# A change to a kernel

A Trainium2 kernel in Tile. Each change is traced through the code before it is run; then its result is given, and at the end why.

## The inputs

From the reference program:

~~~python
D_MODEL = 1024
BATCH = 1
SEQ = 256
DEPTH = 2
DEC_BATCH = 1
DEC_SEQ = 1024
PAST_LEN = 256
GRID_W = 64
N_EVEN = (DEPTH + 1) // 2
N_ODD = DEPTH // 2
EPS = 1e-6
ROPE_BASE = 10000.0
NEG_INF = -1e30
Q_BLOCK = 128
A_HEADS = 16
A_KV_HEADS = 4
A_HEAD_DIM = 64
A_WIDTH = A_HEADS * A_HEAD_DIM
A_KV_WIDTH = A_KV_HEADS * A_HEAD_DIM
WINDOW = 128
BLOCK = 128
B_HEADS = 4
B_HEAD_DIM = 256
B_WIDTH = B_HEADS * B_HEAD_DIM
B_CHUNK = 64
B_CONV = 3
C_HEADS = 16
C_NOPE = 64
C_ROPE = 32
C_VDIM = 64
C_Q_RANK = 384
C_KV_RANK = 256
C_WIDTH = C_HEADS * C_VDIM
AB_SIZES = [A_WIDTH, A_KV_WIDTH, A_KV_WIDTH, A_WIDTH, B_WIDTH, B_WIDTH, B_WIDTH, B_WIDTH, B_WIDTH, 4 * B_HEADS]
AB_IN = sum(AB_SIZES)
AB_SPLITS = [sum(AB_SIZES[:i + 1]) for i in range(len(AB_SIZES) - 1)]
C_SIZES = [C_Q_RANK, C_KV_RANK, C_ROPE, C_WIDTH]
C_IN = sum(C_SIZES)
C_SPLITS = [sum(C_SIZES[:i + 1]) for i in range(len(C_SIZES) - 1)]
kernel_name = "hybrid_dit_swa_mlstm_mla_step"
F32 = jnp.float32
~~~

The reference program's inputs, by name, type and shape:

~~~text
x_prompt: float32 [1, 256, 1024]
x_sample: float32 [1, 1024, 1024]
cache_a_k: float32 [1, 1, 256, 4, 64]
cache_a_v: float32 [1, 1, 256, 4, 64]
state_b_mem: float32 [1, 1, 2, 4, 256, 256]
state_b_norm: float32 [1, 1, 2, 4, 256]
state_b_max: float32 [1, 1, 2, 4]
cache_c_kv: float32 [1, 1, 256, 256]
cache_c_krope: float32 [1, 1, 256, 32]
c: float32 [1, 1024]
c_ctx: float32 [1024]
norm_g: float32 [2, 1024]
w_mod: float32 [2, 1024, 3072]
b_mod: float32 [2, 3072]
w_in_ab: float32 [1, 1024, 7696]
sink_a: float32 [1, 16]
conv_b: float32 [1, 3, 2048]
gate_bias_b: float32 [1, 16]
norm_b: float32 [1, 1024]
w_out_ab: float32 [1, 2048, 1024]
w_in_c: float32 [1, 1024, 1696]
q_norm_c: float32 [1, 384]
w_qb_c: float32 [1, 384, 1536]
kv_norm_c: float32 [1, 256]
w_kvb_c: float32 [1, 256, 2048]
w_out_c: float32 [1, 1024, 1024]
final_norm: float32 [1024]
~~~

## The kernel

This version passes the check below. Parts that the changes do not touch are left out, as marked.

~~~python
import itertools
from contextlib import ExitStack
from functools import partial
import numpy as np
import concourse.bass as bass
import concourse.tile as tile
from concourse import mybir
F32 = mybir.dt.float32
F32R = mybir.dt.float32r
BF16 = mybir.dt.bfloat16
AF = mybir.ActivationFunctionType
ALU = mybir.AluOpType
# ... lines 13 to 15 left out
D = 1024
# ... lines 17 to 20 left out
NT = T // 128
KD = D // 128
# ... lines 23 to 27 left out
def _rope_tables(n_tok, width, grid_w=64, base=10000.0):
    half = width // 4
# ... lines 30 to 33 left out
    cos = np.zeros((width, n_tok), f32)
    sin = np.zeros((width, n_tok), f32)
# ... lines 36 to 43 left out
    reps = 128 // width
# ... lines 45 to 65 left out
class Kern:
    def __init__(self, tc, I, O, dbg):
        self.tc, self.nc, self.I, self.O, self.dbg = tc, tc.nc, I, O, dbg
        self.uid = 0
    def nm(self, s):
        self.uid += 1
        return f"{s}_{self.uid}"
    def mm(self, out, lhsT, rhs, start, stop):
        return self.nc.tensor.matmul(out, lhsT, rhs, start=start, stop=stop)
# ... lines 75 to 77 left out
    def t(self, pool, shape, dt, tag, bufs=None):
        return pool.tile(shape, dt, tag=tag, name=self.nm(tag), **({"bufs": bufs} if bufs else {}))
    def set_psum(self, **banks):
        for p in getattr(self, "psum", {}).values():
            p.release()
        self.psum = {k: self.tc.alloc_tile_pool(name=self.nm("ps" + k), bufs=n, space=PSUM, reuse_waits="tile")
                     for k, n in banks.items()}
# ... lines 85 to 96 left out
    def dma(self, out, in_):
        f = lambda a: a.bitcast(F32) if a.dtype == F32R else a
        self.nc.sync.dma_start(f(out), f(in_))
    def dma_act(self, out, in_):
        self.nc.scalar.dma_start(out, in_)
def body(tc, I, O, dbg=None, stop_at=None):
    K = Kern(tc, I, O, dbg)
    with ExitStack() as ctx:
        K.const = ctx.enter_context(tc.tile_pool(name="const", bufs=1))
        K.dram = ctx.enter_context(tc.tile_pool(name="dram", bufs=1, space=DRAM))
        K.left = lambda n: tc.alloc_tile_pool(name=n, bufs=1, side="left", reuse_waits="tile")
        K.right = lambda n: tc.alloc_tile_pool(name=n, bufs=1, side="right", reuse_waits="tile")
        K.set_psum(S=6, T=2)
# ... lines 110 to 113 left out
def pipelined(gens, ahead):
    waiting = []
    for g in gens:
        for use in g:
            waiting.append(use)
            if len(waiting) > ahead:
                waiting.pop(0)()
            yield
    for use in waiting:
        use()
def setup_consts(K):
    nc, c = K.nc, K.const
    small = c.tile([128, 6, 128], F32, tag="small", name="small")
    K.dma(small, K.I["k_small"].rearrange("p (a f) -> p a f", a=6))
    K.small = small
    K.ident = small[:, 0, :]
    K.mbf = c.tile([128, 3, 128], BF16, tag="mbf", name="mbf")
    nc.vector.tensor_copy(K.mbf[:, 0, :], small[:, 0, :])
    nc.vector.tensor_copy(K.mbf[:, 1:3, :], small[:, 4:6, :])
    unit = c.tile([128, 5], F32, tag="unit", name="unit")
    nc.vector.memset(unit, 0.0)
    nc.vector.memset(unit[:, 1:2], 1.0)
    K.vpad = unit[:, 1:5].rearrange("p (a e) -> p a e", a=2)
    K.sel = [unit[:, 1:3], unit[:, 0:2]]
    K.mhalf = c.tile([128, 1], F32, tag="mhalf", name="mhalf")
    nc.vector.memset(K.mhalf, -0.5)
def setup_cond(K, sp):
    nc, c = K.nc, K.const
    K.condT = c.tile([128, 16], F32, tag="condT", name="condT")
    crow = sp.tile([16, 128], F32, tag="crow", name="crow")
    cth = sp.tile([16, 128], F32, tag="cth", name="cth")
    K.dma(crow[0:8, :], K.I["c"].rearrange("a (k p) -> (a k) p", p=128))
    K.dma(crow[8:16, :], K.I["c_ctx"].rearrange("(k p) -> k p", p=128))
    nc.scalar.activation(cth, crow, AF.Tanh, scale=0.5)
    nc.vector.scalar_tensor_tensor(crow, cth, 1.0, crow, ALU.add, ALU.mult)
    ps = K.ps()
    K.tr(ps[:, 0:16], crow)
    nc.vector.tensor_copy(K.condT, ps[:, 0:16])
    grow = sp.tile([16, 128], F32, tag="grow", name="grow")
    K.dma(grow, K.I["norm_g"].rearrange("l (k p) -> (l k) p", p=128))
    K.gcol = c.tile([128, 16], F32, tag="gcol", name="gcol")
    ps = K.ps()
    K.tr(ps[:, 0:16], grow)
    nc.vector.tensor_copy(K.gcol, ps[:, 0:16])
    brow = sp.tile([16, 128], F32, tag="brow", name="brow")
    K.dma(brow, K.I["b_mod"][0, 0:2 * D].rearrange("(k p) -> k p", p=128))
    K.bcol = sp.tile([128, 16], F32, tag="bcol", name="bcol")
    ps = K.ps()
    K.tr(ps[:, 0:16], brow)
    nc.vector.tensor_copy(K.bcol[:, 0:8], ps[:, 0:8])
    nc.vector.tensor_scalar(K.bcol[:, 8:16], ps[:, 8:16], 1.0, None, ALU.add)
    K.modd = [K.t(K.dram, [2, 3 * D], F32, f"modd{l}") for l in range(2)]
    K.A = [None, None]
    K.Bm = [None, None]
def mod_load(K, pool, k):
    ws = []
    for i in range(2):
        w = K.t(pool, [128, KD, 128], F32, "wm", 4)
        f = slice(i * D + k * 128, i * D + (k + 1) * 128)
        K.dma(w, K.I["w_mod"][0, :, f].rearrange("(k p) f -> p k f", p=128))
        ws.append(w)
    return ws
def mod_start(K, pool, k, ws):
    nc, l, c = K.nc, 0, K.const
    if k == 0:
        K.A[l], K.Bm[l] = [c.tile([128, 2, 8], F32, tag=f"{n}{l}", name=f"{n}{l}") for n in "AB"]
    ps = K.ps()
    for i in range(2):
        for j in range(KD):
            K.mm(ps[0:2, i * 128:(i + 1) * 128], K.condT[:, j:16:8], ws[i][:, j, :], j == 0, j == KD - 1)
    rows = K.t(pool, [2, 256], F32, "mrow", 3)
    nc.scalar.mul(rows, ps[0:2, 0:256], 0.5)
    def columns():
        pc = K.ps()
        for i in range(2):
            K.tr(pc[:, 2 * i:2 * i + 2], rows[:, i * 128:(i + 1) * 128])
        nc.vector.tensor_scalar(K.Bm[l][:, :, k], pc[:, 0:2], K.bcol[:, k:k + 1], None, ALU.add)
        nc.vector.tensor_scalar(K.A[l][:, :, k], pc[:, 2:4], K.bcol[:, 8 + k:9 + k], K.gcol[:, k:k + 1],
                                ALU.add, ALU.mult)
    return columns
def mod_ab(K, l, mv):
    nc, c = K.nc, K.const
    A = c.tile([128, 2, 8], F32, tag=f"A{l}", name=f"A{l}")
    B = c.tile([128, 2, 8], F32, tag=f"B{l}", name=f"B{l}")
    for cd in range(2):
        nc.vector.tensor_copy(B[:, cd, :], mv[:, cd, 0, :])
# ... lines 200 to 243 stand in the diff
    def load(self):
        if self.w is None:
            self.w = load_w(self.K, self.wp, self.K.I[self.src][0], self.cols, *self.size)
    def run(self):
        yield from self.fn(self.w)
def weave(main, n, side, total, lag=0):
    spent = 0
    for i in range(n):
        next(main, None)
        while spent * n < (i + 1 - lag) * total:
            spent += next(side, total)
    for _ in side:
        pass
class Dense:
    def __init__(self, blocks):
        self.blocks, self.mods, self.t = blocks, iter(()), -8
    def run(self, *args):
        for _ in self.stream(*args):
            pass
    def stream(self, n, step=0):
        for _ in range(n):
            b = self.blocks.pop(0)
            b.load()
            if self.blocks:
                self.blocks[0].load()
            for cost in b.run():
                self.t += cost if step else 0
                while step and self.t >= step:
                    next(self.mods, None)
                    self.t -= step
                yield cost
def mod_cols(K, l, sp):
    nc = K.nc
    rows = K.t(sp, [32, 128], F32, "modrow", 1)
    for a in range(2):
        K.dma(rows[a * 16:(a + 1) * 16, :], K.modd[l][a, 0:2 * D].rearrange("(k p) -> k p", p=128))
    ps = K.psT()
    K.tr(ps[:, 0:32], rows)
    mc = K.t(sp, [128, 32], F32, "modc", 1)
    nc.vector.tensor_copy(mc, ps[:, 0:32])
    mod_ab(K, l, mc.rearrange("p (c a k) -> p c a k", c=2, a=2))
def gate_rows(K, p, l):
    return [gate_row(K, p, l, cd, f"gate{cd}") for cd in range(2)]
def gate_row(K, p, l, cd, tag="gate"):
    t = K.t(p, [128, D], F32, tag, 1)
    K.dma(t, K.modd[l][cd:cd + 1, 2 * D:3 * D].to_broadcast([128, D]))
    return t
def rstd_of(K, pool, ss, n, eps, tag):
    nc = K.nc
    w = ss.shape[1]
    r = K.t(pool, [128, w], F32, tag, 4)
    nc.vector.tensor_scalar(r, ss, 1.0 / n, eps, ALU.mult, ALU.add)
    nc.gpsimd.tensor_tensor(r, r, K.mhalf.to_broadcast([128, w]), ALU.pow)
    return r
def hT_chunk(K, l, ci, xs_tiles, tmp_pool):
    nc = K.nc
    tok0, N = CHUNKS[ci]
    cd = 0 if ci < 2 else 1
    A, B = K.A[l], K.Bm[l]
    for k in range(KD):
        ps = K.psT()
        for i, xs in enumerate(xs_tiles):
            K.tr(ps[:, i * 128:(i + 1) * 128], xs[:, k * 128:(k + 1) * 128])
        t = K.t(tmp_pool, [128, 512], F32, "hT_t", 2)
        nc.vector.tensor_scalar(t[:, 0:N], ps[:, 0:N], A[:, cd, k:k + 1], B[:, cd, k:k + 1], ALU.mult, ALU.add)
        hh = K.hTh[ci][:, k, :]
        hl = K.hTl[ci][:, k, :]
        nc.scalar.copy(hh, t[:, 0:N])
        (nc.gpsimd if k % 3 == 2 else nc.vector).tensor_sub(hl, t[:, 0:N], hh.bitcast(F32))
def xT_tile(K, x, xT):
    for a in range(0, KD, 4):
        ps = K.psT()
        for k in range(4):
            K.tr(ps[:, k * 128:(k + 1) * 128], x[:, (a + k) * 128:(a + k + 1) * 128])
        dst, src = xT[:, a:a + 4, :], ps.rearrange("p (k t) -> p k t", k=4)
        if a:
            K.nc.vector.tensor_copy(dst, src)
        else:
            K.nc.scalar.copy(dst, src)
def xT_mod(K, l, ci, k, t):
    nc = K.nc
    cd = 0 if ci < 2 else 1
    hh, hl = K.hTh[ci][:, k, :], K.hTl[ci][:, k, :]
    nc.vector.tensor_scalar(t, t, K.A[l][:, cd, k:k + 1], K.Bm[l][:, cd, k:k + 1], ALU.mult, ALU.add)
    nc.scalar.copy(hh, t)
    (nc.gpsimd if (k + ci) % 2 else nc.vector).tensor_sub(hl, t, hh.bitcast(F32))
def norm_x(K, pool, x, bufs=5):
    nc = K.nc
    xs = K.t(pool, [128, D], F32, "xs", bufs)
    ss = K.t(pool, [128, 1], F32, "xss", 4)
    nc.scalar.activation(xs, x, AF.Square, accum_out=ss)
    r = rstd_of(K, pool, ss, D, EPS, "xr")
# ... lines 336 to 343 left out
def load_w(K, wp, src, cols, bufs=8, width=256, kt=2):
    nc = K.nc
    F = sum(n for _, n in cols)
    out = []
    for a in range(0, KD, kt):
        wf = K.t(wp, [128, kt, width], F32, "wf", 2)[:, :, 0:F]
        wh = K.t(wp, [128, kt, width], F32R, "wh", bufs)[:, :, 0:F]
        wl = K.t(wp, [128, kt, width], F32R, "wl", bufs)[:, :, 0:F]
# ... lines 352 to 359 left out
def proj_T(K, w, fs, ci, M=128):
    N = CHUNKS[ci][1]
    ps = K.ps()
    out = ps[0:M, 0:N]
    for k in range(KD):
# ... lines 365 to 369 left out
        K.mm(out, b, h, False, k == KD - 1)
    return ps
def proj_N(K, w, fs, F, tt):
    ci, i = chunk_of(tt)
    s = slice(i * 128, (i + 1) * 128)
    ps = K.ps()
    out = ps[:, 0:F]
    for k in range(KD):
        wh, wl = w[k]
        h, l = K.hTh[ci][:, k, s], K.hTl[ci][:, k, s]
        a, b = wh[:, fs:fs + F], wl[:, fs:fs + F]
        K.mm(out, h, a, k == 0, False)
        K.mm(out, h, b, False, False)
        K.mm(out, l, a, False, k == KD - 1)
    return ps
ROT16 = [(i + 16) % 32 for i in range(32)]
ROT8 = [(i // 16) * 16 + (i % 16 + 8) % 16 for i in range(32)]
def rope(K, pool, ps, P, tok0, N, tab, rot, eng=None):
    nc = K.nc
    t = K.t(pool, [128, 512], F32, "rp_t", 2)
    s = K.t(pool, [128, 512], F32, "rp_s", 2)
    nc.vector.tensor_mul(t[0:P, 0:N], ps[0:P, 0:N], tab[0:P, 0, tok0:tok0 + N])
    nc.vector.stream_shuffle(s[0:P, 0:N], ps[0:P, 0:N], rot)
    nc.gpsimd.tensor_mul(s[0:P, 0:N], s[0:P, 0:N], tab[0:P, 1, tok0:tok0 + N])
    (eng or nc.vector).tensor_add(t[0:P, 0:N], t[0:P, 0:N], s[0:P, 0:N])
    return t
def split_out(K, pool, src, P, N, scale, dh, dl, eng=None):
    nc = K.nc
    src = src[0:P, 0:N]
    h = K.t(pool, [128, 512], F32R, "so_h", 2)[0:P, 0:N]
    l = K.t(pool, [128, 512], F32R, "so_l", 2)[0:P, 0:N]
    if scale is None:
        nc.scalar.copy(h, src)
        (eng or nc.vector).tensor_sub(l, src, h.bitcast(F32))
    else:
        nc.scalar.mul(h, src, scale)
        nc.vector.scalar_tensor_tensor(l, src, scale, h.bitcast(F32), ALU.mult, ALU.subtract)
    K.dma(dh, h)
    K.dma(dl, l)
def vsplit_out(K, pool, src, ng, dst):
    nc = K.nc
    t = K.t(pool, [128, 512], F32R, "so_h", 2)[:, 0:ng * 128].rearrange("p (g a d) -> p g a d", g=ng, a=2)
    s = src.rearrange("p (g d) -> p g d", g=ng)
    nc.scalar.copy(t[:, :, 0, :], s)
    nc.vector.tensor_sub(t[:, :, 1, :], s, t[:, :, 0, :].bitcast(F32))
    K.dma(dst, t)
def silu2_out(K, pool, ps, N, dst, tag="sz_th"):
    nc = K.nc
    th = K.t(pool, [128, 512], F32, tag, 2)[:, 0:N]
    nc.scalar.activation(th, ps[:, 0:N], AF.Tanh, scale=0.5)
    nc.vector.scalar_tensor_tensor(th, th, 1.0, ps[:, 0:N], ALU.add, ALU.mult)
    K.dma(dst, th if len(dst.shape) == 2 else th.rearrange("p (c t) -> p c t", t=128))
def layer_ab(K):
    nc, I = K.nc, K.I
    left, right = K.left, K.right
    d = K.d = {}
    dram = lambda shape, dt, n: K.t(K.dram, shape, dt, n)
    d["vhl"] = dram([12, 128, 4, 128], F32R, "vhl")
    d["kh"], d["kl"] = [[dram([128, 1536], F32R, f"k{s}{j}") for j in range(2)] for s in "hl"]
    d["qh"], d["ql"] = [[dram([256, T], F32R, f"q{s}{g}") for g in range(4)] for s in "hl"]
    d["sza"] = [dram([256, T], F32, f"sza{g}") for g in range(4)]
    d["aT"] = [dram([KD, 128, 128], F32, f"aT{t}") for t in range(NT)]
    d["bT"] = [dram([KD, 128, 128], F32, f"bT{t}") for t in range(NT)]
    d["in"] = [dram([NT, 128, 1028], F32, f"in{h}") for h in range(4)]
    d["st"] = [dram([NT, 128, 1024], F32, f"st{h}") for h in range(4)]
    d["sd"] = [dram([NT, 128, 256], F32R, f"sd{h}") for h in range(4)]
    d["g"] = dram([4, NT, 2, 3, 128], F32, "grow")
    K.hTh, K.hTl = [], []
    hp = right("hT0")
    for ci, (t0, N) in enumerate(CHUNKS):
        K.hTh.append(hp.tile([128, KD, N], F32R, tag=f"hh{ci}", name=f"hTh{ci}"))
        K.hTl.append(hp.tile([128, KD, N], F32R, tag=f"hl{ci}", name=f"hTl{ci}"))
    wp = K.wp = right("w0")
    sp = left("start")
    setup_cond(K, sp)
    def load_x(tt):
        x = K.t(sp, [128, D], F32, "xin", 6)
        K.dma(x, x_src(K, tt))
        ss = K.t(sp, [128, 1], F32, "xss", 4)
        jk = K.t(sp, [128, D], BF16, "xjk", 1)
        nc.scalar.activation(jk, x, AF.Square, accum_out=ss)
        r = rstd_of(K, sp, ss, D, EPS, "xr")
# ... lines 452 to 458 stand in the diff
    done, ready, late = [], [], []
    def start_x(tt):
        x = load_x(tt)
        ci, i = chunk_of(tt)
        def rest():
            xT_tile(K, x, xT[ci][:, :, i * 128:(i + 1) * 128])
            if i == CHUNKS[ci][1] // 128 - 1:
                ready.append(ci)
                for j in done:
                    xT_mod(K, 0, ci, j, xT[ci][:, j, :])
        return rest
    def start_mod(k):
        ws = mod_load(K, sp, k)
        fin = mod_start(K, sp, k, ws)
        def rest():
            fin()
            done.append(k)
            for ci in ready:
                xT_mod(K, 0, ci, k, xT[ci][:, k, :])
        return rest
    xs, ks = iter(range(NT)), iter(range(KD))
    for n, a in enumerate("mxmxmxmxmxmxmxmxxx"):
        late.append(start_x(next(xs)) if a == "x" else start_mod(next(ks)))
        if n == 12:
            blocks[0].load()
        if len(late) > 2:
            late.pop(0)()
    for f in late:
        f()
    sp.release()
    gp = left("gates")
    tp = right("bproj")
# ... lines 491 to 517 stand in the diff
    K.dma(rtab, I["k_ropea"].rearrange("p (a t) -> p a t", a=2))
    blocks.append(DenseBlock(K, wp, [(O_KA, 256)], partial(a_keys, K), 6, 272))
    for g in range(4):
        blocks += a_proj(K, wp, g)
    weave(ml[3].first(), 10, dense.stream(2), 60)
    weave(ml[3].second(), 10, dense.stream(2), 2*30)
    bp.release()
    K.set_psum(D=2, mm=1, V=1, T=2)
    ap = left("att")
    a_sinks(K, ap)
    attn = pipelined([a_attn(K, ap, g) for g in range(4)], 2)
    banks = itertools.cycle((partial(K.bank, "mm"), K.psT, K.psT))
    def beside(n):
        K.ps = lambda: next(banks)()
        for i, cost in enumerate(dense.stream(5)):
            if i == n:
                del K.ps
            yield cost
    weave(attn, 21, beside(6), 150, 0)
    tp.release()
    wp.release()
    hp.release()
    p = right("wo1")
    w = I["w_out_ab"][0]
    ks = [8, 9, 10, 11, 12, 13, 14, 15, 0, 1, 2, 3]
    wt = load_wout(K, p, w, ks)
    K.y1 = [K.t(K.dram, [128, D], F32, f"y1_{t}") for t in range(NT)]
    K.y2 = [K.t(K.dram, [128, D], F32, f"y2_{t}") for t in range(NT)]
    gate = gate_rows(K, p, 0)
    def first_part(tts):
        for tt in tts:
            srcs = [(d["bT"][tt], 0, 6), (d["bT"][tt], 6, 8, d["aT"][tt], 0, 4)]
            K.dma(K.y1[tt], out_tile(K, p, srcs, wt, gate[0 if tt < 8 else 1], x_src(K, tt), 6))
            yield 1
    weave(attn, 4 * NT + 1 - 21, first_part(range(9)), 9, 7)
    K.ps = lambda: next(banks)()
    for _ in first_part(range(9, NT)):
        pass
    p.release()
    ap.release()
    gp.release()
    del K.ps
    K.set_psum(S=5, T=3)
    p = left("wo2")
    wt = load_wout(K, p, w, range(4, 8))
    hp = K.hp1 = right("hT1")
    K.hTh, K.hTl = [], []
    for ci, (t0, N) in enumerate(CHUNKS):
        K.hTh.append(hp.tile([128, KD, N], F32R, tag=f"hh{ci}", name=f"h1Th{ci}"))
        K.hTl.append(hp.tile([128, KD, N], F32R, tag=f"hl{ci}", name=f"h1Tl{ci}"))
    wp = K.w1 = right("w1")
    sp = right("cst")
    K.cblocks = c_blocks(K)
    K.cblocks[0].load()
    xst = []
    for tt in range(NT):
        if tt in (0, 8):
            gate = gate_row(K, p, 0, tt // 8)
        y = out_tile(K, p, [(d["aT"][tt], 4, 8)], wt, gate, K.y1[tt], 4, xb=2)
        K.dma(K.y2[tt], y)
        xst.append(norm_x(K, sp, y, 4))
        ci, i = chunk_of(tt)
        if i == CHUNKS[ci][1] // 128 - 1:
            hT_chunk(K, 1, ci, xst, sp)
            xst = []
    sp.release()
    p.release()
def load_wout(K, p, src, ks):
    nc = K.nc
    stage = [K.t(p, [128, D], F32, "o_y", 2) for _ in range(2)]
    out = [[p.tile([128, D], F32R, tag=f"{t}{i}", name=K.nm(t)) for t in ("woh", "wol")] for i in range(len(ks))]
    for i, (k, (wh, wl)) in enumerate(zip(ks, out)):
        wf = stage.pop(0) if stage else K.t(p, [128, D], F32, "o_y", 2)
        K.dma(wf, src[k * 128:(k + 1) * 128, :])
        nc.scalar.copy(wh, wf)
        (nc.gpsimd if i % 3 else nc.vector).tensor_sub(wl, wf, wh.bitcast(F32))
    return out
def out_tile(K, p, srcs, wt, gate, res, nk, each=None, xb=1, fast=False):
    nc = K.nc
    x = K.t(p, [128, D], F32, "o_x", xb)
    K.dma(x, res)
    y = K.t(p, [128, D], F32, "o_y", 2)
    parts = []
    for src in srcs:
# ... lines 602 to 612 left out
        parts += [(ah[:, k, :], al[:, k, :]) for k in range(n)]
    last = len(parts) - 1
    for n in range(2):
        sl = slice(n * 512, (n + 1) * 512)
        ps = K.ps()
        for i, ((ah, al), (wh, wl)) in enumerate(zip(parts, wt)):
# ... lines 619 to 627 left out
    nc, I, d, tp = K.nc, K.I, K.d, K.tp
    for tt in range(NT):
        ps = proj_N(K, wt, 0, 272, tt)
# ... lines 631 to 643 left out
    nc, I, d, tp, rtab = K.nc, K.I, K.d, K.tp, K.rtab
# ... lines 645 to 668 left out
def a_sinks(K, ap):
    nc = K.nc
    K.sink = ap.tile([128, 16], F32, tag="sink", name="sink")
    K.dma(K.sink, K.I["sink_a"].to_broadcast([128, 16]))
# ... lines 673 to 689 left out
def a_attn(K, ap, g):
# ... lines 691 to 701 left out
    for b in range(NT):
# ... lines 703 to 719 left out
        for pr in range(2):
# ... lines 721 to 724 left out
            for hi in range(2):
                h = 4 * g + 2 * pr + hi
                S = K.t(K.psum["D"], [128, 1024], F32, "D")
# ... lines 728 to 746 left out
def a_use(K, ap, PP, VA, kbs, off, sz, g, b):
    nc, d = K.nc, K.d
    av = K.psV()
    for i, kb in enumerate(kbs):
# ... lines 751 to 763 left out
    nc.vector.scalar_tensor_tensor(o[0:64], avv[0:64, :, 0, :], 0.5, o[0:64], ALU.mult, ALU.add)
    nc.vector.scalar_tensor_tensor(o[64:128], avv[64:128, :, 1, :], 0.5, o[64:128], ALU.mult, ALU.add)
    nc.gpsimd.tensor_mul(sz, o, sz)
    K.dma(d["aT"][b][2 * g:2 * g + 2].rearrange("j p t -> p j t"), sz)
def gates(K, pp, gp, gt):
    nc, I = K.nc, K.I
    cw = gp.tile([48, 128], F32, tag="cwr", name="cwr")
    K.dma(cw, I["conv_b"][0].rearrange("j (k p) -> (j k) p", p=128))
    K.cw = pp.tile([128, 3, 16], F32, tag="cw", name="cw")
    ps = K.psT()
# ... lines 774 to 779 left out
    K.nb = pp.tile([128, 8], F32, tag="nb", name="nb")
    ps = K.psT()
# ... lines 782 to 784 left out
    K.dma(gb, I["gate_bias_b"].to_broadcast([128, 16]))
    nc.vector.tensor_add(gt, gt, gb.unsqueeze(1).to_broadcast([128, NT, 16]))
# ... lines 787 to 800 left out
    nc.vector.tensor_scalar(z, e, 2.0, None, ALU.add)
# ... lines 802 to 805 left out
    nc.vector.tensor_scalar(s, z2, co[8], co[7], ALU.mult, ALU.add)
    for i in range(6, -1, -1):
        nc.vector.tensor_mul(s, s, z2)
        nc.vector.tensor_scalar(s, s, co[i], None, ALU.add)
# ... lines 810 to 836 left out
    nc.vector.tensor_tensor_scan(B[f, :], rst[f, :], LF[f, :], 0.0, ALU.mult, ALU.add)
    nc.vector.tensor_tensor_scan(B[b, ::-1], rst[b, ::-1], LF[b, ::-1], 0.0, ALU.mult, ALU.add)
    for lo, hi, ini in ((0, TS, True), (TS, T, False)):
        for rows, rev in ((f, False), (b, True)):
# ... lines 841 to 843 left out
            nc.vector.tensor_tensor_scan(v[0], v[1], v[2], m0[rows, :] if ini else 0.0, ALU.add, ALU.max)
# ... lines 845 to 847 left out
    mp = gp.tile([36, NT], F32, tag="mp", name="mp")
    mn = gp.tile([36, NT], F32, tag="mn", name="mn")
    bl = gp.tile([36, NT], F32, tag="bl", name="bl")
    for X in (mp, mn, bl):
# ... lines 852 to 858 left out
    nc.vector.tensor_copy(mp[f, 1:8], mn[f, 0:7])
    nc.vector.tensor_copy(mp[f, 0:1], m0[f, :])
    nc.vector.tensor_copy(mp[f, 9:10], mn[f, 8:9])
    nc.vector.tensor_copy(mp[b, 0:7], mn[b, 1:8])
    nc.vector.tensor_copy(mp[b, 7:8], m0[b, :])
    nc.vector.tensor_copy(mp[b, 8:9], mn[b, 9:10])
# ... lines 865 to 868 left out
    bc = lambda X: X.unsqueeze(2).to_broadcast([36, NT, 128])
    r3 = lambda X: X.rearrange("p (c t) -> p c t", t=128)
    nc.vector.tensor_add(r3(wi), r3(u), bc(mp))
# ... lines 872 to 876 left out
    nc.vector.tensor_add(dl, dl, mp)
# ... lines 878 to 887 left out
    K.w0 = pp.tile([128, 2, 4, NT], F32, tag="w0b", name="w0b")
    for a in range(2):
        K.dma(K.w0[:, a], d["w0"][32 * a:32 * a + 4, :].rearrange("h c -> (h c)").unsqueeze(0)
                          .to_broadcast([128, 4 * NT]).rearrange("p (h c) -> p h c", h=4))
    yield
    K.cols = []
    for nm, src in (("cv", v), ("cws", ws), ("cem", M)):
        col = pp.tile([128, NT, 36], F32, tag=nm, name=nm)
        ps = K.psT()
# ... lines 897 to 900 left out
def b_proj(K, wp, tp, h):
    nc, d = K.nc, K.d
    def qk_block(qk, wt):
        for j in range(2):
# ... lines 905 to 915 left out
            for t0, n, o in ((0, TS, 1), (TS, TP, TS + 3)):
                xv = x[:, t0:t0 + n]
                nc.gpsimd.tensor_scalar(xv, pre[:, o:o + n], cw[:, 1:2], 1.0, ALU.mult, ALU.mult)
                nc.vector.scalar_tensor_tensor(xv, pre[:, o - 1:o - 1 + n], cw[:, 0:1], xv, ALU.mult, ALU.add)
                nc.vector.scalar_tensor_tensor(xv, pre[:, o + 1:o + 1 + n], cw[:, 2:3], xv, ALU.mult, ALU.add)
            nc.scalar.activation(th, x, AF.Tanh, scale=1.0 if qk == 0 else 16.0)
            nc.vector.scalar_tensor_tensor(x, th, 1.0, x, ALU.add, ALU.mult)
# ... lines 923 to 949 left out
def mlstm(K, bp, h):
    nc, I, d = K.nc, K.I, K.d
# ... lines 952 to 960 left out
    def prep(c, dr, kT, qT, um, km, sd):
# ... lines 962 to 972 left out
        nc.vector.tensor_mul(um, S[:, 0:128].unsqueeze(1).to_broadcast([128, 2, 128]), um)
        nc.scalar.copy(sd[:, :, 0, :], um)
        nc.vector.tensor_sub(sd[:, :, 1, :], um, sd[:, :, 0, :].bitcast(F32))
    def step(c, dr, sample, first, last, other, turn=False):
# ... lines 977 to 984 left out
        K.dma(g[:, i:], d["g"][h, c, dr, i:].unsqueeze(0).to_broadcast([128, 3 - i, 128]))
# ... lines 986 to 1010 left out
        zero = first and not sample
        K.mm(out, sl, vh, False, zero)
        key = (dr, sample)
        if first:
            st[key] = new_state(dr, sample)
        C = st[key]
        if not zero:
            qw = K.t(bp, [128, 2, 128], F32, "qw", 2)
            nc.gpsimd.tensor_mul(qw, qT, g[:, 2, :].unsqueeze(1).to_broadcast([128, 2, 128]))
# ... lines 1020 to 1031 left out
        if not (sample and last):
# ... lines 1033 to 1037 left out
            dC = [K.psS() for _ in range(2)]
# ... lines 1039 to 1043 left out
            for j in range(2):
                if zero:
                    nc.vector.tensor_copy(C[:, j, :], dC[j][:, 0:258])
                else:
                    nc.vector.scalar_tensor_tensor(C[:, j, :], C[:, j, :], K.w0[:, dr, h, c:c + 1], dC[j][:, 0:258],
                                                   ALU.mult, ALU.add)
# ... lines 1050 to 1060 left out
        nc.vector.scalar_tensor_tensor(hh, out[:, 0:256], r[:, 0:1], sf[:, 256:512], ALU.mult, ALU.add)
        nc.vector.scalar_tensor_tensor(hh, tho, 1.0, hh, ALU.add, ALU.mult)
# ... lines 1063 to 1073 left out
    def first():
        for i in range(4):
            step(i, 0, True, i == 0, False, True, i == 3)
            yield
            step(7 - i, 1, True, i == 0, False, True, i == 3)
            if i == 1:
                yield
                step(8, 0, False, True, False, True)
                yield
                step(9, 1, False, True, False, True)
            yield
    def second():
        for i in range(4, 8):
            step(i, 0, True, False, i == 7, False, i == 4)
            yield
            step(7 - i, 1, True, False, i == 7, False, i == 4)
            if i == 5:
                yield
                step(9, 0, False, False, True, False)
                yield
                step(8, 1, False, False, True, False)
                for dr in range(2):
                    C = st[(dr, False)]
                    K.dma(K.O["new_state_b_mem"][0, 0, dr, h].rearrange("(j p) e -> p j e", p=128), C[:, :, 0:256])
                    K.dma(K.O["new_state_b_norm"][0, 0, dr, h].rearrange("(j p e) -> p j e", p=128, e=1),
                          C[:, :, 256:257])
            yield
    return first, second
class Mlstm:
    def __init__(self, K, bp, h):
        self.first, self.second = mlstm(K, bp, h)
QSC = float((64 + 32) ** -0.5)
def c_blocks(K):
# ... lines 1107 to 1110 left out
    d["sz"] = [dram([128, T], F32, f"csz{j}") for j in range(8)]
    d["aT"] = [dram([KD, 128, 256], F32, f"caT{c}") for c in range(5)]
    def z_block(z, wt):
        for ci, (t0, N) in enumerate(CHUNKS):
            for j in range(2):
                ps = proj_T(K, wt, j * 128, ci)
                silu2_out(K, K.w1, ps, N, d["sz"][2 * z + j][:, t0:t0 + N])
                yield 5
    def u_block(b, wt):
        for ci, (t0, N) in enumerate(CHUNKS):
            for i in range(N // 128):
                tt = t0 // 128 + i
                ps = proj_N(K, wt, 0, 336, tt)
                K.nc.scalar.copy(K.u[tt][:, b * 336:b * 336 + 336], ps[:, 0:336])
                if b:
                    u_norm(K, tt)
                yield 4
            if b:
                k_rope(K, ci)
    block = lambda o, n, f: DenseBlock(K, K.w1, [(o, n)], f, 5, 336, src="w_in_c")
    z = [block(672 + 256 * i, 256, partial(z_block, i)) for i in range(4)]
    u = [block(336 * i, 336, partial(u_block, i)) for i in range(2)]
    return [z[0]] + u + z[1:]
def u_norm(K, tt):
    nc, u, p = K.nc, K.u[tt], K.cu
    ss = K.t(p, [128, 2], F32, "uss", 3)
    jk = K.t(p, [128, 384], F32, "ujk", 1)
    nc.scalar.activation(jk, u[:, 0:384], AF.Square, accum_out=ss[:, 0:1])
    nc.scalar.activation(jk[:, 0:256], u[:, 384:640], AF.Square, accum_out=ss[:, 1:2])
    r = K.t(p, [128, 2], F32, "ur", 3)
    nc.vector.tensor_scalar(r[:, 0:1], ss[:, 0:1], 1.0 / 384, EPS, ALU.mult, ALU.add)
    nc.vector.tensor_scalar(r[:, 1:2], ss[:, 1:2], 1.0 / 256, EPS, ALU.mult, ALU.add)
    nc.gpsimd.tensor_tensor(r, r, K.mhalf.to_broadcast([128, 2]), ALU.pow)
    nc.vector.tensor_scalar(u[:, 0:384], u[:, 0:384], r[:, 0:1], None, ALU.mult)
    nc.vector.tensor_scalar(u[:, 384:640], u[:, 384:640], r[:, 1:2], None, ALU.mult)
    if tt >= 8:
        rows = slice((tt - 8) * 128, (tt - 7) * 128)
        K.dma(K.O["new_cache_c_krope"][0, 0, rows, :], u[:, 640:672])
        cko = K.t(p, [128, 256], F32, "cko", 1)
        nc.vector.tensor_mul(cko, u[:, 384:640], K.kvb)
        K.dma(K.O["new_cache_c_kv"][0, 0, rows, :], cko)
def k_rope(K, ci):
    t0, N = CHUNKS[ci] if ci < 3 else (0, 256)
    pt = K.psT()
    for i in range(N // 128):
        K.tr(pt[0:32, i * 128:(i + 1) * 128], K.cc[:, i, 256:288] if ci == 3 else K.u[t0 // 128 + i][:, 640:672])
    src = rope(K, K.cu, pt, 32, t0, N, K.rtab, ROT8) if ci < 2 else pt
    o = (0, 512, 1280, 1024)[ci]
    split_out(K, K.cu, src[0:32, 0:N], 32, N, None, *[K.dc["kr"][s][:, o:o + N] for s in range(2)])
def split_sb(K, src, h, l, scale=None):
    nc = K.nc
    if scale is None:
        nc.scalar.copy(h, src)
        nc.vector.tensor_sub(l, src, h.bitcast(F32))
    else:
        nc.scalar.mul(h, src, scale)
        nc.vector.scalar_tensor_tensor(l, src, scale, h.bitcast(F32), ALU.mult, ALU.subtract)
def layer_c(K):
    nc, I, d = K.nc, K.I, K.dc
    left, right = K.left, K.right
    cu = K.cu = left("cu")
    qnr = cu.tile([5, 128], F32, tag="qnr", name="qnr")
    K.dma(qnr[0:3, :], I["q_norm_c"].rearrange("a (k p) -> (a k) p", p=128))
    K.dma(qnr[3:5, :], I["kv_norm_c"].rearrange("a (k p) -> (a k) p", p=128))
    K.kvb = cu.tile([128, 256], F32, tag="kvb", name="kvb")
    K.dma(K.kvb, I["kv_norm_c"].to_broadcast([128, 256]))
    K.rtab = cu.tile([128, 2, TS], F32, tag="rtabc", name="rtabc")
    K.cc = cu.tile([128, 2, 288], F32, tag="cc", name="cc")
    K.u = [cu.tile([128, 672], F32, tag=f"u{t}", name=f"u{t}") for t in range(NT)]
    dense = Dense(K.cblocks)
    dense.run(1)
    K.dma(K.rtab, I["k_ropec"].rearrange("p (a t) -> p a t", a=2))
    K.dma(K.cc[:, :, 0:256], I["cache_c_kv"][0, 0].rearrange("(a p) f -> p a f", p=128))
    K.dma(K.cc[:, :, 256:288], I["cache_c_krope"][0, 0].rearrange("(a p) f -> p a f", p=128))
    ncol = cu.tile([128, 5], F32, tag="ncol", name="ncol")
    ps = K.psT()
    K.tr(ps[:, 0:5], qnr)
    nc.vector.tensor_scalar(ncol[:, 0:3], ps[:, 0:3], QSC, None, ALU.mult)
    nc.vector.tensor_copy(ncol[:, 3:5], ps[:, 3:5])
    dense.run(2)
# ... lines 1191 to 1197 stand in the diff
    K.w1.release()
    K.hp1.release()
    lp = right("lat")
    cq = [[lp.tile([128, 3, N], F32R, tag=f"cq{s}{c}", name=f"cq{s}{c}") for c, (_, N) in enumerate(CHUNKS)]
          for s in range(2)]
    ckv = [[lp.tile([128, 2, 512], F32R, tag=f"ckv{s}{c}", name=f"ckv{s}{c}") for c in range(3)] for s in range(2)]
    wp = right("cw")
    sets = [right("ckv0"), right("cvr")]
    C = Mla(K, wp, cq, ckv)
    C.add_set(sets[0])
    C.weights_v(0)
    C.weights(0)
    sp = left("cqr")
    wr = [sp.tile([128, 3, 512], F32R, tag=f"wr{s}", name=f"wr{s}") for s in range(2)]
    for k in range(3):
        v = [t[:, k, :].rearrange("p (h c) -> p h c", h=16) for t in wr]
        nc.scalar.copy(v[0], wq[:, k, :, 64:96])
        nc.gpsimd.tensor_sub(v[1], wq[:, k, :, 64:96], v[0].bitcast(F32))
    for ci, (t0, N) in enumerate(CHUNKS):
        for k in (0, 1, 2, 3, 4):
            pt = K.psT()
            for i in range(N // 128):
                K.tr(pt[:, i * 128:(i + 1) * 128], K.u[t0 // 128 + i][:, k * 128:(k + 1) * 128])
            if k < 3:
                dst = [t[ci][:, k, :] for t in cq]
            else:
                o = 256 if ci == 2 else 0
                dst = [t[ci][:, k - 3, o:o + N] for t in ckv]
            split_sb(K, pt[:, 0:N], *dst, scale=ncol[:, k:k + 1])
        if ci == 2:
            for k in range(2):
                pt = K.psT()
                for i in range(2):
                    K.tr(pt[:, i * 128:(i + 1) * 128], K.cc[:, i, k * 128:(k + 1) * 128])
                split_sb(K, pt[:, 0:256], *[t[2][:, k, 0:256] for t in ckv])
        for q in range(4):
            ps = K.ps()
            C.products(ps[:, 0:N], [t[:, :, q * 128:(q + 1) * 128] for t in wr], [t[ci] for t in cq], 3)
            src = rope(K, cu, ps, 128, t0, N, K.rtab, ROT8) if ci < 2 else ps
            split_out(K, cu, src[:, 0:N], 128, N, None, *[d["qr"][s][q][:, t0:t0 + N] for s in range(2)],
                      eng=nc.gpsimd if q + ci < 3 and ci < 2 else None)
    sp.release()
    cu.release()
    ap = C.ap = left("catt")
    C.add_queries(ap)
    C.add_values(ap, sets[1])
    for c in range(3):
        C.keys(0, c)
    C.queries(0, 0)
    for c in range(3):
        for i in range(2):
            C.values(0, c, i)
    C.add_set(ap)
    K.set_psum(S=3, T=3, V=1, mm=1)
    for p in range(7):
        C.pair(p, C.fill(p))
    fin = {}
    def start_fin():
        for pool in (sets[1], sets[0], wp, lp):
            pool.release()
        p = fin["p"] = right("fin")
        fin["w"] = load_wout(K, p, I["w_out_c"][0], range(KD))
        fin["fn"] = p.tile([128, D], F32, tag="fn", name="fn")
        K.dma(fin["fn"], I["final_norm"].unsqueeze(0).to_broadcast([128, D]))
    def out(tt):
        p = fin["p"]
        if tt in (0, 8):
            fin["gate"] = gate_row(K, p, 1, tt // 8)
        src = d["aT"][tt // 2][:, :, (tt % 2) * 128:(tt % 2) * 128 + 128]
        dst = K.O["y_sample"][0, tt * 128:(tt + 1) * 128] if tt < 8 else K.O["y_prompt"][0, (tt - 8) * 128:(tt - 7) * 128]
        ss = K.t(p, [128, 4], F32, "fss", 3)
        def square(sl, y, x):
            nc.scalar.activation(x[:, sl], y[:, sl], AF.Square, accum_out=ss[:, sl.start // 512:sl.start // 512 + 1])
        y = out_tile(K, p, [(src, 0, 4), (src, 4, 8)], fin["w"], fin["gate"], K.y2[tt], 4, square, fast=tt == NT - 1)
        nc.vector.tensor_add(ss[:, 2:3], ss[:, 0:1], ss[:, 1:2])
        r = rstd_of(K, p, ss[:, 2:3], D, EPS, "fr")
        for n in range(0, D, 512):
            sl = slice(n, n + 512)
            nc.vector.scalar_tensor_tensor(y[:, sl], y[:, sl], r[:, 0:1], fin["fn"][:, sl], ALU.mult, ALU.mult)
            K.dma(dst[:, sl], y[:, sl])
# ... lines 1278 to 1280 left out
    K.ps = K.psS
    for tt in range(4, NT):
        out(tt)
    fin["p"].release()
    ap.release()
class Mla:
    SLOTS = ((3, 4, 5), (0, 1, 2), (3, 5, 0), (4, 6, 1), (0, 2, 4), (3, 5, 1), (4, 6, 3), (0, 2, 1))
    def __init__(self, K, wp, cq, ckv):
        self.K, self.wp, self.cq, self.ckv = K, wp, cq, ckv
        self.w, self.KV, self.Q, self.queue = {}, [], [], []
        self.wv = {}
        self.use, self.ahead, self.tail = self.uses(), 0, None
    def add_set(self, pool):
        K, kr, n = self.K, self.K.dc["kr"], len(self.KV)
# ... lines 1295 to 1308 left out
    def add_queries(self, pool):
        K = self.K
        for c, (_, N) in enumerate(CHUNKS):
# ... lines 1312 to 1317 left out
        K, wp, nc = self.K, self.wp, self.K.nc
# ... lines 1319 to 1330 left out
        K, wp, nc = self.K, self.wp, self.K.nc
# ... lines 1332 to 1349 left out
        ps = self.K.ps()
        self.products(ps, self.w[p][1], [t[c] for t in self.ckv], 2)
        self.spread(ps, self.KV[p % 2], slice(c * 512, (c + 1) * 512))
    def values(self, q, c, i):
        K = self.K
        ps = K.ps()
# ... lines 1356 to 1363 left out
        K, (t0, N) = self.K, CHUNKS[ci]
        ps = K.ps()
# ... lines 1366 to 1381 left out
    def pair(self, p, fill):
        n = 0
        for _ in self.scores(p):
            self.ahead += 1
            if self.ahead > 6 and self.use_step():
# ... lines 1387 to 1394 left out
    def use_step(self):
        if next(self.use) == "empty":
            return False
        self.ahead -= 1
        return True
    def scores(self, p):
        K, nc, ap, keys = self.K, self.K.nc, self.ap, self.KV[p % 2]
# ... lines 1402 to 1467 left out
    def uses(self):
        K, nc = self.K, self.K.nc
        pending = None
        o = sz = None
        while True:
# ... lines 1473 to 1483 left out
            for i in range(0, nk, 2):
# ... lines 1485 to 1496 left out
                def pending(i=i, ph=ph, pl=pl, av=av, p=p, par=par, t0=t0, kb0=kb0, nk=nk, o=o, sz=sz):
# ... lines 1498 to 1506 left out
                    nc.vector.scalar_tensor_tensor(o[r], av[r, 0:256], 0.5, o[r], ALU.mult, ALU.add)
# ... lines 1508 to 1512 left out
_INS = ["x_prompt", "x_sample", "cache_a_k", "cache_a_v", "state_b_mem", "state_b_norm", "state_b_max", "cache_c_kv",
        "cache_c_krope", "c", "c_ctx", "norm_g", "w_mod", "b_mod", "w_in_ab", "sink_a", "conv_b", "gate_bias_b",
# ... lines 1515 to 1519 left out
def kernel(**inputs):
# ... lines 1521 to 1523 left out
    arrays, I, O = {}, {}, {}
# ... lines 1525 to 1528 left out
        I[n] = nc.dram_tensor(f"in_{n}", a.shape, mybir.dt.from_np(a.dtype), kind="ExternalInput").ap()
# ... lines 1530 to 1534 left out
    return tuple(r.results[0][f"out_{n}"] for n, _ in _OUTS)
~~~

## The check

Each version is built for the chip and then run in the instruction-level simulator with its race detector on. The run must end, and the outputs must be finite and agree with the reference within bounds. A version can fail by a data race, a semaphore race, a deadlock, NaN or inf, wrong values, a read of memory that it has not written, or a refusal by the build. The simulator fills memory that was never written with NaN and refuses most reads of bytes that still belong to an earlier tile. Tile gives a tile its slot at its first write; tiles of one tag take their slots in the order in which the code first writes them, while other ready work may be reordered; a deadlock over slots is found when the kernel is built.

## Change 1, to the kernel above

~~~diff
--- before.py
+++ after.py
@@ -200,44 +200,45 @@
         nc.vector.scalar_tensor_tensor(A[:, cd, :], mv[:, cd, 1, :], 1.0, K.gcol[:, l * 8:(l + 1) * 8],
                                        ALU.add, ALU.mult)
     K.A[l], K.Bm[l] = A, B
-def mod_steps(K, p, blocks, ahead):
+def mod_steps(K, p, blocks, ahead, width=512):
     nc = K.nc
-    parts = [(l, f, k) for l, f in blocks for k in range(0, KD, 2)]
+    parts = [(l, f, k) for l, f in blocks for k in range(KD)]
     asked = []
     def ask():
         if parts:
             l, f, k = parts.pop(0)
-            w = K.t(p, [128, 2, 128], F32, "mw", ahead)
-            K.dma(w, K.I["w_mod"][l, k * 128:(k + 2) * 128, f:f + 128].rearrange("(k p) f -> p k f", p=128))
+            w = K.t(p, [128, width], F32, "mw", ahead)
+            K.dma(w, K.I["w_mod"][l, k * 128:(k + 1) * 128, f:f + width])
             asked.append(w)
     def total(l, f, acc):
         ps = K.ps()
         for cd in range(2):
-            K.mm(ps[0:2, 0:128], K.sel[cd], acc[:, cd], cd == 0, cd == 1)
-        bm = K.t(p, [2, 128], F32, "bmod", 2)
-        K.dma(bm, K.I["b_mod"][l:l + 1, f:f + 128].to_broadcast([2, 128]))
-        nc.vector.scalar_tensor_tensor(bm, ps[0:2, 0:128], 0.5, bm, ALU.mult, ALU.add)
-        K.dma(K.modd[l][:, f:f + 128], bm)
+            K.mm(ps[0:2, 0:width], K.sel[cd], acc[:, cd], cd == 0, cd == 1)
+        bm = K.t(p, [2, width], F32, "bmod", 1)
+        K.dma(bm, K.I["b_mod"][l:l + 1, f:f + width].to_broadcast([2, width]))
+        nc.vector.scalar_tensor_tensor(bm, ps[0:2, 0:width], 0.5, bm, ALU.mult, ALU.add)
+        K.dma(K.modd[l][:, f:f + width], bm)
     for _ in range(ahead):
         ask()
     late = None
     for l, f in blocks:
-        acc = K.t(p, [128, 2, 128], F32, "macc", 2)
-        for k in range(0, KD, 2):
+        acc = K.t(p, [128, 2, width], F32, "macc", 2)
+        for k in range(KD):
             w = asked.pop(0)
-            for i in range(2):
-                for cd in range(2):
-                    c = K.condT[:, cd * KD + k + i:cd * KD + k + i + 1]
-                    if k + i == 0:
-                        nc.vector.tensor_scalar(acc[:, cd], w[:, i], c, None, ALU.mult)
-                    else:
-                        nc.vector.scalar_tensor_tensor(acc[:, cd], w[:, i], c, acc[:, cd], ALU.mult, ALU.add)
+            for cd in range(2):
+                c = K.condT[:, cd * KD + k:cd * KD + k + 1]
+                if k == 0:
+                    nc.vector.tensor_scalar(acc[:, cd], w, c, None, ALU.mult)
+                else:
+                    nc.vector.scalar_tensor_tensor(acc[:, cd], w, c, acc[:, cd], ALU.mult, ALU.add)
             ask()
-            if late and k == 6:
+            if late and k == 5:
                 late()
+                late = None
             yield
         late = partial(total, l, f, acc)
-    late()
+    if late:
+        late()
 class DenseBlock:
     def __init__(self, K, wp, cols, fn, *size, src="w_in_ab"):
         self.K, self.wp, self.cols, self.fn, self.size, self.src, self.w = K, wp, cols, fn, size, src, None
@@ -452,7 +453,7 @@
         nc.vector.tensor_scalar(x, x, r[:, 0:1], None, ALU.mult)
         return x
     gt = K.const.tile([128, NT, 16], F32, tag="gt", name="gt")
-    mods = [(0, 2 * D + f) for f in range(0, D, 128)] + [(1, f) for f in range(0, 2 * D, 128)]
+    mods = [(0, 2 * D + f) for f in range(0, D, 512)] + [(1, f) for f in range(0, 2 * D, 512)]
     blocks = [DenseBlock(K, wp, [(O_VA, 256), (O_G, 16)], partial(a_values, K, gt), 6, 272)]
     dense = Dense(blocks)
     xT = [sp.tile([128, KD, N], F32, tag=f"xT{ci}", name=f"xT{ci}") for ci, (_, N) in enumerate(CHUNKS)]
@@ -491,27 +492,22 @@
     for h in range(4):
         blocks += b_proj(K, wp, tp, h)
     mp = left("mod")
-    dense.mods = mod_steps(K, mp, mods[:14], 4)
+    dense.mods = mod_steps(K, mp, mods, 4)
     K.tp = gtp = left("gtmp")
     dense.run(1, 3)
     weave(gates(K, gp, gtp, gt), 5, dense.stream(1, 3), 30)
     dense.run(4, 3)
     for _ in dense.mods:
         pass
+    mod_cols(K, 1, mp)
     gtp.release()
     mp.release()
     K.set_psum(S=3, mm=2, V=1, T=2)
     bp = left("mls")
     ml = [Mlstm(K, bp, h) for h in range(4)]
-    mp = left("mod2")
-    dense.mods = mod_steps(K, mp, mods[14:], 2)
     for h in range(3):
-        weave(ml[h].first(), 10, dense.stream(3, 8), 90)
-        weave(ml[h].second(), 10, dense.stream(2, 8), 60)
-    for _ in dense.mods:
-        pass
-    mod_cols(K, 1, mp)
-    mp.release()
+        weave(ml[h].first(), 10, dense.stream(3), 90)
+        weave(ml[h].second(), 10, dense.stream(2), 60)
     tp.release()
     tp = K.tp = right("aproj")
     rtab = K.rtab = tp.tile([128, 2, TS], F32, tag="rtab", name="rtab")
@@ -1191,7 +1187,7 @@
     k_rope(K, 3)
     wq = cu.tile([128, 3, 16, 96], F32, tag="wq", name="wq")
     K.dma(wq, I["w_qb_c"][0].rearrange("(k p) (h c) -> p k h c", p=128, c=96))
-    dense.mods = mod_steps(K, cu, [(1, 2 * D + f) for f in range(0, D, 128)], 6)
+    dense.mods = mod_steps(K, cu, [(1, 2 * D + f) for f in range(0, D, 256)], 4, 256)
     dense.run(3, 2.5)
     for _ in dense.mods:
         pass
~~~

### Trace

1. Hunks, in order.
 - `mod_steps`: gains `width=512`; `parts` holds one entry per k. `mw` becomes [128, width] and `macc` [128, 2, width]. `bmod` becomes [2, width] with one buffer. `late` is called at k == 5 and cleared.
 - `mods`: step 512, so 2 + 4 = 6 blocks in place of 24.
 - `layer_ab`: all six blocks run from pool `mod`; `mod_cols(K, 1, mp)` moves ahead of `gtp.release()`. Pool `mod2` and its drain go, and the two mlstm weaves in the loop over three heads use `dense.stream(3)` and `dense.stream(2)` without a step.
 - `layer_c`: width 256, ahead 4, four blocks in pool `cu`.

2. Do the indices cover the data? Block (0, 2048) reads `w_mod[0, k*128:(k+1)*128, 2048:2560]`; the next starts at 2560 and ends at 3072. Layer 1 blocks start at 0, 512, 1024 and 1536, and the last ends at 2048. In `layer_c`, the starts 2048, 2304, 2560 and 2816 end at 3072. Every column that `gate_row` and `mod_cols` read is written, with no gap or overlap.

3. The consumption of `parts`, by hand for `mods`: 6 * 8 = 48 entries. The prologue asks for 4. Trip 0 pops entry 0, and `ask()` adds entry 4. Trip 24 (block 3, k = 0) pops entry 24 and asks for 28. Trips 44 to 47 pop the last entries, and `ask()` finds `parts` empty. `asked.pop(0)` never meets an empty list. For `layer_c`, 32 entries go the same way.

4. Can the `mw` slots deadlock? There are four slots with four tiles outstanding. Entry 4 is first written after the two vector instructions that read entry 0 have been issued in program order. Its DMA waits for those readers, and they wait for entry 0's DMA, which is earlier on the sync queue. No edge leads back to entry 4.

5. The arithmetic. With cd = 0, k = 0, `c` is `condT[:, 0:1]`; with cd = 1, k = 7 it is column 15. The old form used `cd * KD + k + i`, the same set of columns. The k == 0 branch writes each `acc[:, cd]` in full before `scalar_tensor_tensor` reads it. `w` is [128, 512] and `acc[:, cd]` is [128, 512], both from partition 0, with an F32 [128, 1] scalar. The operands are legal and start in one quadrant. In-place reuse of `acc` between consecutive vector instructions needs a semaphore by the Trainium skill's vector page (the DRAIN does not make it safe); Tile tracks that tile and emits the wait.

6. Is `late` called once per block? Block 0 has `late = None`, so nothing runs at k == 5. Block 1 at k = 5 totals block 0, clears `late`, then after k = 7 sets the partial for block 1. Block 5 totals block 4; the trailing `if late` finds block 5's partial and totals it. `acc`, `l` and `f` are bound by `partial`, so the later loop values do not leak in. Six totals for six blocks.

7. `macc` with two slots: block 2's acc needs block 0's slot. Block 0's readers are the matmuls of its total, issued at block 1, k = 5, before block 2's first write. `bmod` has one slot: total n + 1 loads `bm` only after the store of total n to `modd`. That store waits for a vector instruction fed by total n's own load and matmuls, all earlier. No cycle, only less overlap.

8. PSUM. `ps[0:2, 0:512]` in F32 is 2048 bytes, exactly one bank, and the moving operand is 512 columns, the maximum that the skill's PSUM page allows. `K.mm` starts with cd == 0 and stops with cd == 1 over the same region. `sel[0]` is unit columns 1 and 2, values 1 and 0; `sel[1]` is columns 0 and 1, values 0 and 1. Row cd receives the partition sum of acc cd. Both matmuls write two output rows, so row 1 receives 0 plus its own sum.

9. `mod_cols` at its new place. It reads `K.modd[1][a, 0:2048]`. Do all the writers come before it? `for _ in dense.mods: pass` makes sure that the generator has run to its end, final total included, so the four layer 1 stores precede the read in program order on a tracked DRAM tile. `rows` is filled at 0:16 and 16:32, then transposed to 32 columns. `K.psT()` needs pool T, which the earlier `set_psum(S=6, T=2)` supplies and `gates` also uses in this phase. `K.gcol` was written in `setup_cond`. A1 and B1 live in `const`, so the release of `mp` does not touch them; `hT_chunk(K, 1, ...)` reads them later.

10. What went with the removed block? `mod2` sat on top of `mls` and was released alone, so the left stack order stays `gates`, `mls`. At the top, `gtp.release()` then `mp.release()` still goes in stack order. Tiles added to `mp` after `gtmp` exists are not new: the generator is lazy, and its first tile also appears after `left("gtmp")`. With step 0, `self.t += 0` and `while step and ...` never advances `mods`; it is exhausted anyway. `layer_c` makes its own `Dense` with t = -8 and sets `mods` before `run(3, 2.5)`, then drains it.

11. Space in `cu`: before, 6 * 1024 + 2 * 1024 + 2 * 512 = 9216 bytes. After, 4 * 1024 + 2 * 2048 + 1024 = 9216 bytes. Equal.

12. Space in `mod`: before, 4 * 1024 + 2 * 1024 + 2 * 512 = 7168 bytes. After, 4 * 2048 + 2 * 4096 + 2048 = 18432, plus `modrow` 512 and `modc` 128, so 19072. Growth is about 11.6 KiB while `hT0` (1280 * 8 * 4 * 2 = 81920 bytes), `w0` (2 * 2176 + 12 * 2176 = 30464), `gates`, `gtmp` and `bproj` are live. The tiles of `gtmp` and `bproj` are mostly in left-out lines, so the total cannot be formed. The mlstm phase loses `mod2` and is relieved.

13. Weighing. Ordering, slot turnover, PSUM extent and column coverage all close on printed lines. The riskiest new access is the earlier read of `modd[1]` in `mod_cols`, closed by the drain loop immediately before it. What remains open is the SBUF total of the gates phase, 11.6 KiB larger; a build refusal is the only fault in view, and no printed line establishes it. The forecast is a pass.

Verdict before the run: it passes the check (chance of passing: 72 in 100).

### Result

The version passed the check. It also gave the right result on a Trainium2 chip.

## Why change 1 passed

A near version was refused by the build:

~~~text
ValueError: Not enough space for pool "cu" with 90.71875 kb per partition, max_allocated=0 in MemoryType.SB. There was 87.53125 kb per partition left
  Pool allocated at kernel.py:107
  line 1530, in kernel: body(tc, I, O)
  line 104, in body: with ExitStack() as ctx:
~~~

From that version to this one:

~~~diff
--- before.py
+++ after.py
@@ -201,6 +201,5 @@
                                        ALU.add, ALU.mult)
     K.A[l], K.Bm[l] = A, B
-MODW = 512
-def mod_steps(K, p, blocks, ahead):
+def mod_steps(K, p, blocks, ahead, width=512):
     nc = K.nc
     parts = [(l, f, k) for l, f in blocks for k in range(KD)]
@@ -209,20 +208,20 @@
         if parts:
             l, f, k = parts.pop(0)
-            w = K.t(p, [128, MODW], F32, "mw", ahead)
-            K.dma(w, K.I["w_mod"][l, k * 128:(k + 1) * 128, f:f + MODW])
+            w = K.t(p, [128, width], F32, "mw", ahead)
+            K.dma(w, K.I["w_mod"][l, k * 128:(k + 1) * 128, f:f + width])
             asked.append(w)
     def total(l, f, acc):
         ps = K.ps()
         for cd in range(2):
-            K.mm(ps[0:2, 0:MODW], K.sel[cd], acc[:, cd], cd == 0, cd == 1)
-        bm = K.t(p, [2, MODW], F32, "bmod", 1)
-        K.dma(bm, K.I["b_mod"][l:l + 1, f:f + MODW].to_broadcast([2, MODW]))
-        nc.vector.scalar_tensor_tensor(bm, ps[0:2, 0:MODW], 0.5, bm, ALU.mult, ALU.add)
-        K.dma(K.modd[l][:, f:f + MODW], bm)
+            K.mm(ps[0:2, 0:width], K.sel[cd], acc[:, cd], cd == 0, cd == 1)
+        bm = K.t(p, [2, width], F32, "bmod", 1)
+        K.dma(bm, K.I["b_mod"][l:l + 1, f:f + width].to_broadcast([2, width]))
+        nc.vector.scalar_tensor_tensor(bm, ps[0:2, 0:width], 0.5, bm, ALU.mult, ALU.add)
+        K.dma(K.modd[l][:, f:f + width], bm)
     for _ in range(ahead):
         ask()
     late = None
     for l, f in blocks:
-        acc = K.t(p, [128, 2, MODW], F32, "macc", 2)
+        acc = K.t(p, [128, 2, width], F32, "macc", 2)
         for k in range(KD):
             w = asked.pop(0)
@@ -455,5 +454,5 @@
         return x
     gt = K.const.tile([128, NT, 16], F32, tag="gt", name="gt")
-    mods = [(0, 2 * D + f) for f in range(0, D, MODW)] + [(1, f) for f in range(0, 2 * D, MODW)]
+    mods = [(0, 2 * D + f) for f in range(0, D, 512)] + [(1, f) for f in range(0, 2 * D, 512)]
     blocks = [DenseBlock(K, wp, [(O_VA, 256), (O_G, 16)], partial(a_values, K, gt), 6, 272)]
     dense = Dense(blocks)
@@ -1189,5 +1188,5 @@
     wq = cu.tile([128, 3, 16, 96], F32, tag="wq", name="wq")
     K.dma(wq, I["w_qb_c"][0].rearrange("(k p) (h c) -> p k h c", p=128, c=96))
-    dense.mods = mod_steps(K, cu, [(1, 2 * D + f) for f in range(0, D, MODW)], 3)
+    dense.mods = mod_steps(K, cu, [(1, 2 * D + f) for f in range(0, D, 256)], 4, 256)
     dense.run(3, 2.5)
     for _ in dense.mods:
~~~

The place where the near version was refused is pool `cu` in `layer_c`, which holds the `mod_steps` tiles beside `wq` and ten `u` tiles. The lines that keep it right are the new parameter `width=512` and the call `mod_steps(K, cu, ..., 4, 256)`. Per partition this takes 4 × 1024 for `mw`, 2 × 2048 for `macc` and 1 × 1024 for `bmod`, 9216 bytes. The old call took 6 × 1024 + 2 × 1024 + 2 × 512, also 9216, so `cu` does not grow.

The near version used one width everywhere and called with ahead 3. That takes 3 × 2048 + 2 × 4096 + 2048 = 16384 bytes, 7 KiB more. The message gives 90.71875 KiB needed and 87.53125 left, a shortfall of 3.1875 KiB. Without the 7 KiB, `cu` needs 83.71875 and fits with 3.8125 to spare, the space left being unchanged by the differing lines. The rule, that a pool must fit in the space left per partition, comes from the message.

The values hold too. Four blocks of 256 cover columns 2048 to 3071, and six blocks of 512 cover the rest that is read. A total of 512 F32 columns fills exactly one 2 KiB bank, the limit on the skill's PSUM page. `for _ in dense.mods: pass` makes sure that every store to columns 0 to 2047 of `modd[1]` has been issued before `mod_cols` reads them; the later columns are stored in `layer_c` and `mod_cols` does not read them.

The trace in hindsight. The forecast was right. Step 11 decided it: 9216 bytes in `cu` before and after. The trace did not single this out as the tight place; step 13 named the read of `modd[1]` as riskiest, which the drain closes. Step 12 left open the SBUF total of the gates phase, since `gtmp` and `bproj` lie mostly in left-out lines; its growth of 19072 − 7168 = 11904 bytes recounts correctly, and the passing build settles that it fits. The forecast thus rested in part on unseen tile sizes there. The passing run and the chip run also agree with steps 3 to 9 on slot turnover, the one-bank output and the order before `mod_cols`.

To carry over. When a shared helper's tile width grows, add up its tiles in bytes for each pool that calls it, with that call's width and buffer count, because a smaller look-ahead may not pay for wider accumulators.
